# A change to a kernel

A Trainium2 kernel in Tile. Each change is traced through the code before it is run; then its result is given, and at the end why.

## The inputs

From the reference program:

~~~python
D_MODEL = 1024
BATCH = 1
SEQ = 256
DEPTH = 2
HEAD_DIM = 64
GROUP_WIDTH = D_MODEL // 2
GROUP_HEADS = GROUP_WIDTH // HEAD_DIM
RW_HEADS = GROUP_HEADS
RW_DIM = GROUP_WIDTH
DECAY_LORA = 64
AAA_LORA = 64
GATE_LORA = 128
RW_GN_EPS = 64e-5
MLA_HEADS = GROUP_HEADS
MLA_NOPE = HEAD_DIM
MLA_ROPE = HEAD_DIM // 2
MLA_V = HEAD_DIM
MLA_Q_RANK = D_MODEL // 4
MLA_KV_RANK = D_MODEL // 8
FOX_HEADS = GROUP_HEADS
FOX_DIM = GROUP_WIDTH
MOBA_HEADS = GROUP_HEADS
MOBA_DIM = GROUP_WIDTH
MOBA_BLOCK = 256
MOBA_TOPK = 3
MOBA_Q_CHUNK = 32
Q_BLOCK = 128
ROPE_THETA = 10000.0
NORM_EPS = 1e-6
D_FF = 256 * ((8 * D_MODEL // 3 + 255) // 256)
N_EXPERTS = 8
TOP_K = 2
D_EXPERT = 7 * D_MODEL // 2
RW_SIZES = (RW_DIM, RW_DIM, RW_DIM, DECAY_LORA, AAA_LORA, GATE_LORA)
RW_COLS = sum(RW_SIZES)
MLA_SIZES = (MLA_Q_RANK, MLA_KV_RANK, MLA_ROPE)
IN0_COLS = RW_COLS + sum(MLA_SIZES)
FOX_SIZES = (FOX_DIM, FOX_DIM, FOX_DIM, FOX_HEADS)
FOX_COLS = sum(FOX_SIZES)
def setup_inputs(seed: int = 0) -> dict:
    key = jax.random.key(seed)
    ks = iter(jax.random.split(key, 40))
    D = D_MODEL
    def nrm(shape, scale):
        return scale * jax.random.normal(next(ks), shape, jnp.float32)
    def gain(n):
        return 1.0 + nrm((n,), 0.05)
    return {
        'x': nrm((BATCH, SEQ, D), 1.0),
        'norm_mix_0': gain(D),
        'w_in_0': nrm((D, IN0_COLS), D ** -0.5),
        'shift_mu_0': jax.random.uniform(next(ks), (RW_COLS,), jnp.float32, 0.2, 0.8),
        'rw_w0_0': jax.random.uniform(next(ks), (RW_DIM,), jnp.float32, -6.0, -1.0),
        'rw_w2_0': nrm((DECAY_LORA, RW_DIM), DECAY_LORA ** -0.5),
        'rw_a0_0': nrm((RW_DIM,), 0.1),
        'rw_a2_0': nrm((AAA_LORA, RW_DIM), AAA_LORA ** -0.5),
        'rw_g2_0': nrm((GATE_LORA, RW_DIM), GATE_LORA ** -0.5),
        'rw_kk_0': 0.85 + nrm((RW_DIM,), 0.05),
        'rw_ka_0': 1.0 + nrm((RW_DIM,), 0.05),
        'rw_rk_0': nrm((RW_HEADS, HEAD_DIM), 0.1),
        'rw_lnx_g_0': gain(RW_DIM),
        'rw_lnx_b_0': nrm((RW_DIM,), 0.02),
        'mla_qnorm_0': gain(MLA_Q_RANK),
        'mla_wuq_0': nrm((MLA_Q_RANK, MLA_HEADS * (MLA_NOPE + MLA_ROPE)), MLA_Q_RANK ** -0.5),
        'mla_kvnorm_0': gain(MLA_KV_RANK),
        'mla_wukv_0': nrm((MLA_KV_RANK, MLA_HEADS * (MLA_NOPE + MLA_V)), MLA_KV_RANK ** -0.5),
        'w_out_0': nrm((MIX0_OUT, D), MIX0_OUT ** -0.5),
        'norm_ffn_0': gain(D),
        'ffn_wg_0': nrm((D, D_FF), D ** -0.5),
        'ffn_wu_0': nrm((D, D_FF), D ** -0.5),
        'ffn_wd_0': nrm((D_FF, D), D_FF ** -0.5),
        'norm_mix_1': gain(D),
        'w_in_1': nrm((D, IN1_COLS), D ** -0.5),
        'fox_bf_1': 3.0 + nrm((FOX_HEADS,), 0.5),
        'w_out_1': nrm((MIX1_OUT, D), MIX1_OUT ** -0.5),
        'norm_ffn_1': gain(D),
        'router_1': nrm((D, N_EXPERTS), D ** -0.5),
        'moe_wg_1': nrm((N_EXPERTS, D, D_EXPERT), D ** -0.5),
        'moe_wu_1': nrm((N_EXPERTS, D, D_EXPERT), D ** -0.5),
        'moe_wd_1': nrm((N_EXPERTS, D_EXPERT, D), D_EXPERT ** -0.5),
        'final_norm': gain(D),
    }
def setup_inputs(seed=0):
    import zlib
    import numpy as np
    out = dict(_drawn_inputs(seed))
    spreads = {}
    factors = {'rw_lnx_b_0': 4.024, 'mla_qnorm_0': 3.06}
    for name, (base, spread) in spreads.items():
        noise = np.random.default_rng([zlib.crc32(name.encode()), seed]).standard_normal(out[name].shape)
        drawn = base * np.exp(spread * noise) if base else spread * noise
        out[name] = __import__('jax').numpy.asarray(drawn.astype(out[name].dtype))
    for name, factor in factors.items():
        out[name] = (out[name] * factor).astype(out[name].dtype)
    return out
~~~

## The kernel

This version passes the check below. Parts that the changes do not touch are left out, as marked.

~~~python
import math
from contextlib import ExitStack, contextmanager
import numpy as np
import concourse.bass as bass
import concourse.tile as tile
from concourse import mybir
from concourse.bass import ds
F32 = mybir.dt.float32
F32R = mybir.dt.float32r
BF = mybir.dt.bfloat16
I32 = mybir.dt.int32
I16 = mybir.dt.int16
# ... lines 13 to 23 left out
DE = 3584
NFC = DE // 512
# ... lines 26 to 36 left out
def _consts():
# ... lines 38 to 40 left out
    same = p[:, None] // 64 == p[None, :] // 64
# ... lines 42 to 64 left out
    k = {"fold": np.concatenate([np.eye(64), np.eye(64)]).astype(f),
         "place": np.broadcast_to(np.array(PLACE, f), (128, 8)).copy(),
         "number": np.broadcast_to(e.astype(f), (128, 8)).copy()}
    return c, d, k, np.concatenate(msk, 1)
_CST, _CSL, _CSK, _MSK = _consts()
# ... lines 70 to 78 left out
_VOFF = {}
# ... lines 80 to 84 left out
def build(tc, I, out, dbg=None, upto=99):
    with ExitStack() as es:
        _build(tc, tc.nc, es, I, out, dbg or {}, upto)
def _build(tc, nc, es, I, out, dbg, upto):
    const = es.enter_context(tc.tile_pool(name="const", bufs=1))
# ... lines 90 to 94 left out
    def right(stack, name, bufs):
        return stack.enter_context(tc.tile_pool(name=name, bufs=bufs, side="right", reuse_waits="tile"))
# ... lines 97 to 106 left out
    def ps(shape, name, tag="ps"):
        return banks[tag].tile(shape, F32, name=name, tag=tag)
    @contextmanager
    def in_order(start=None):
        traced = nc.cur_bb.bb.instructions
        start = len(traced) if start is None else start
# ... lines 113 to 123 left out
    def load_pieces(src, n, piece, mid=None):
        raws = []
        for j in range(0, n, piece):
# ... lines 127 to 129 left out
            raws.append(raw[:, :w])
            if len(raws) == 2 and mid is not None:
# ... lines 132 to 138 left out
    def split_raw(raw):
# ... lines 140 to 142 left out
        split_to(hi[:, :w], lo[:, :w], raw)
        return hi[:, :w], lo[:, :w]
    def split_to(hi, lo, src):
        nc.scalar.copy(out=hi, in_=src)
        nc.vector.tensor_tensor(out=lo, in0=src, in1=hi.bitcast(F32), op=OP.subtract)
    def mm3(o, a, b, start, stop):
        nc.tensor.matmul(o, lhsT=a[0], rhs=b[0], start=start, stop=False)
        nc.tensor.matmul(o, lhsT=a[1], rhs=b[0], start=False, stop=False)
        nc.tensor.matmul(o, lhsT=a[0], rhs=b[1], start=False, stop=stop)
# ... lines 152 to 154 left out
    ident = const.tile([128, 128], F32, name="ident")
    csk = const.tile([128, NCSK], F32, name="csk")
    before = ExitStack()
# ... lines 158 to 161 left out
    def gain(k, n=D, t=None, o=0, eng=None):
        g = t if t is not None else b4([128, D], "gain")
# ... lines 164 to 178 left out
    def preload(func, after=None):
        after = eps if after is None else after.bitcast(F32)
        nc.scalar.activation(dummy, after, func, bias=eps, scale=0.0)
# ... lines 182 to 187 left out
    def late_consts(pool):
# ... lines 189 to 193 left out
        nc.gpsimd.tensor_copy(identb, ident)
# ... lines 195 to 198 left out
    class Blocks:
        def __init__(self, n, name, alloc):
            self.t = [(alloc([128, 4, S], name + "h", F32R), alloc([128, 4, S], name + "l", F32R))
                      for _ in range(-(-n // 4))]
# ... lines 203 to 210 left out
    half = (slice(0, 512), slice(512, 1024))
    def rsqrt(y, x, t):
        nc.vector.tensor_scalar(t.bitcast(I32), x.bitcast(I32), 1, None, op0=OP.logical_shift_right)
        nc.vector.tensor_scalar(y.bitcast(I32), t.bitcast(I32), -1.0, float(0x5F3759DF), op0=OP.mult, op1=OP.add)
        for _ in range(3):
# ... lines 216 to 218 left out
    def rstd(tb, junk, mid=None):
        ss = small.tile([128, 2], F32, name="ss", bufs=4)
        for q in range(2):
            o = junk[:, half[q % (junk.shape[-1] // 512)]]
            nc.scalar.activation(o, h[:, tb, half[q]], AF.Square, accum_out=ss[:, q:q + 1])
        if mid is not None:
# ... lines 225 to 228 left out
        if mid is None:
            nc.vector.reciprocal(rs, rs)
        return rs
    class Norm:
# ... lines 233 to 237 left out
        def scale(self, tb, q):
            c = half[q]
            nc.vector.scalar_tensor_tensor(self.t[tb][:, c], h[:, tb, c], self.rs, self.g[:, c],
                                           op0=OP.mult, op1=OP.mult)
        def transpose(self, tb, q, tag="ps"):
            pt = ps([128, 4, 128], "pt", tag)
            for k in range(4):
                kb = 4 * q + k
                nc.tensor.transpose(pt[:, k, :], self.t[tb][:, kb * 128:(kb + 1) * 128], ident)
            return pt
        def block(self, tb, q, tag="ps"):
            hi, lo = self.u.four(q, tok(tb))
            split_to(hi, lo, self.transpose(tb, q, tag))
    class First:
# ... lines 252 to 254 left out
        def split(self, i):
# ... lines 256 to 258 left out
            nc.scalar.copy(out=hi, in_=raw)
# ... lines 260 to 262 left out
        def run(self, N, sink, tag="ps", at=2):
            acc = [ps([128, self.n], "tp", tag) for _ in range(2)]
            for j, (i, tb) in enumerate(((0, 0), (1, 0), (2, 0), (0, 1), (1, 1), (2, 1), (3, 0), (3, 1))):
                if j == at:
                    for q in range(2):
                        N.block(1, q)
                if i not in self.w:
                    self.split(i)
                tok_step(acc, N.u, self.w[i], self.n, i, tb)
                if i == 3:
                    sink(tb, acc[tb])
    def ring_gain(k):
        return gain(k, t=wraw.tile([128, D], F32, name="raw", tag="raw"))
    def norm_tiles(stack, t=None):
        up = right(stack, "u", 4)
        if t is None:
            tp = right(stack, "un", 2)
            t = [tp.tile([128, D], F32, name="un") for _ in range(2)]
# ... lines 281 to 293 left out
    def last_down(dp, hook, N, first, ptag):
        hook.append(lambda: first and N.block(0, 0, ptag))
        for step in dp:
            if step == "tail":
# ... lines 298 to 300 left out
            if step == "first":
                break
# ... lines 303 to 308 left out
        run(dp)
# ... lines 310 to 317 left out
    def attention(att, qT, kT, vtok, scale, res, tags):
# ... lines 319 to 321 left out
        y = [b4([128, NH, 64], "yt") for _ in range(2)]
        for hh in range(NH):
# ... lines 324 to 334 left out
            nc.vector.tensor_reduce(mx[:, 0:1], sc[:, 0:128], axis=AX.X, op=OP.max)
            nc.vector.tensor_reduce(mx[:, 1:2], sc[:, 128:384], axis=AX.X, op=OP.max)
# ... lines 337 to 345 left out
            for b in range(3):
                nc.tensor.transpose(pt[:, b * 128:(b + 1) * 128], P[:, b * 128:(b + 1) * 128], ident)
            PT = att.tile([128, 384], F32, name="PTs")
            if j % 2:
                nc.scalar.copy(out=PT, in_=pt)
# ... lines 351 to 364 left out
        for tb in range(2):
            pt = ps([128, 4, 128], "pt", tP)
            yf = y[tb].rearrange("p h v -> p (h v)")
            for k in range(4):
                nc.tensor.transpose(pt[:, k, :], yf[:, k * 128:(k + 1) * 128], ident)
            hi, lo = y_.four(0, tok(tb))
            split_to(hi, lo, pt)
            yield
        res.append(y_)
    def down_proj(src, nk, y, func=None, tag="acc", hook=(), ahead=0):
# ... lines 375 to 380 left out
        acc = [[ps([128, 512], "acc", tag) for _ in range(2)] for _ in range(2)]
        steps = [(k, tb) for k in range(nk - tail) for tb in range(2)]
        steps += [(k, tb) for tb in range(2) for k in range(nk - tail, nk)]
        for k, tb in steps:
# ... lines 385 to 387 left out
            if k == nk - tail and tb == 0 and func is not None:
                preload(func, y(nk - 1)[0][:, 0:1])
            for q in range(2):
                c = half[q]
                mm3(acc[tb][q], a, (w[k][0][:, c], w[k][1][:, c]), k == 0, k == nk - 1)
# ... lines 393 to 400 left out
    def tok_step(acc, u, w, n, i, tb):
        for k in range(2):
            kb = 2 * i + k
            c = slice(k * n, (k + 1) * n)
            mm3(acc[tb], u(kb, tok(tb)), (w[0][:, c], w[1][:, c]), kb == 0, kb == 7)
    due = []
    def tok_proj(src, n, u, sink, tag="ps"):
        sp = stream(src, 8 * n, piece=2 * n)
        acc = [ps([128, n], "tp", tag) for _ in range(2)]
        w = {}
        for i, tb in ((0, 0), (1, 0), (0, 1), (1, 1), (2, 0), (2, 1), (3, 0), (3, 1)):
# ... lines 412 to 420 left out
    def col_proj(src, nb, m, u, sink):
        sp = stream(src, nb * 8 * m, piece=8 * m)
        for j in range(nb):
            wh, wl = sp(j)
            a = ps([m, S], "cp")
            for kb in range(8):
                s = slice(kb * m, (kb + 1) * m)
                mm3(a, (wh[:, s], wl[:, s]), u(kb), kb == 0, kb == 7)
            sink(j, a)
            yield
    def run(*gens):
        gens = list(gens)
        while gens:
            for g in list(gens):
                if next(g, "end") == "end":
                    gens.remove(g)
    def first_steps(gen, n):
        for _ in range(n):
            next(gen)
            yield
    def spread(gen, every, fill):
        for n, _ in enumerate(gen):
            if n % every == every - 1:
                next(fill, None)
        run(fill)
    def chain(*gens):
        for g in gens:
            yield from g
    def rope(alloc, dst, src, tab, d, tb, nh):
        co = tab[:, tb, None, 0:d].to_broadcast([128, nh, d])
        a, b = (alloc("rope", nh * d).rearrange("p (h d) -> p h d", d=d) for _ in range(2))
        hd = d // 2
        nc.vector.tensor_tensor(out=a, in0=src, in1=co, op=OP.mult)
        nc.vector.tensor_tensor(out=b[:, :, 0:hd], in0=src[:, :, hd:d],
                                in1=tab[:, tb, None, d:d + hd].to_broadcast([128, nh, hd]), op=OP.mult)
        nc.vector.tensor_tensor(out=b[:, :, hd:d], in0=src[:, :, 0:hd],
                                in1=tab[:, tb, None, d + hd:2 * d].to_broadcast([128, nh, hd]), op=OP.mult)
        nc.vector.tensor_tensor(out=dst, in0=a, in1=b, op=OP.add)
    with ExitStack() as l0:
        set_banks(l0, ps=4, pp0=2, pp1=2)
# ... lines 461 to 473 left out
        nc.sync.dma_start(ident, I["ident"])
# ... lines 475 to 477 left out
        N = Norm(g0, [b4([128, D], "un") for _ in range(2)], b4)
# ... lines 479 to 490 left out
        mo = _VOFF["mu"][0]
        nc.vector.tensor_scalar(omu, vec[:, mo:mo + 14], -1.0, 1.0, op0=OP.mult, op1=OP.add)
# ... lines 493 to 506 left out
        sg, aa, gg, Pt, iP, kn, bb, k2, sq = ({} for _ in range(9))
# ... lines 508 to 535 left out
        def decay(b):
            L = b1("L")
# ... lines 538 to 544 left out
        def keys(bs):
            a = ps([128, 2, 2, 2], "nn")
            for i, b in enumerate(bs):
# ... lines 548 to 556 left out
            for tb in range(2):
                nc.tensor.transpose(t[:, tok(tb)], rn[:, tb].rearrange("p a b -> p (a b)"), ident)
            rT = b1("rT")
            nc.scalar.copy(out=rT[0:4], in_=t)
            yield
            for i, b in enumerate(bs):
# ... lines 563 to 573 left out
        Y, bonus, mv = {}, {}, {}
# ... lines 575 to 580 left out
        def pair(p):
# ... lines 582 to 587 left out
            bd = [blockdiag("bdx", bufs=6)[:, 0] for _ in range(3)]
# ... lines 589 to 594 left out
            for s in halves:
                nc.scalar.copy(out=bV[s, :, s], in_=c4(v[s]))
                for w in range(2):
                    nc.scalar.copy(out=bCR[s, w, :, s], in_=KR[s, :, w, :])
            G = [rt.tile([128, 2, 4, 128], F32, name=f"G{w}") for w in range(2)]
            for w, lh in enumerate((bB, bK)):
# ... lines 601 to 611 left out
            nc.gpsimd.tensor_copy(U, ident[:, None, :].to_broadcast([128, 4, 128]))
# ... lines 613 to 620 left out
            X = rt.tile([128, 4, 128], F32, name="X")
            nc.gpsimd.memset(X, 0.0)
# ... lines 623 to 626 left out
            for w, lh in enumerate((bB, bK, bV)):
                g = ps([128, 4, 128], "tk", pp)
                for c in range(4):
                    nc.tensor.transpose(g[:, c, :], lh[:, c, :], ident)
                if w < 2:
                    nc.scalar.copy(out=tk[w], in_=g)
                else:
                    for s in halves:
                        nc.scalar.copy(out=vs[s], in_=g[s, :, s])
            yield
            for lv in range(1, 6):
# ... lines 638 to 641 left out
                g = ps([128, 4, 128], "X", pp)
                for c in range(4):
                    nc.tensor.matmul(g[:, c, :], lhsT=An[:, c, :], rhs=T[:, c, :], start=True, stop=True)
                nc.scalar.copy(out=part(X, lv, 0), in_=part(g, lv, 0))
                yield
                g = ps([128, 4, 128], "dU", pp)
                for c in range(4):
                    nc.tensor.matmul(g[:, c, :], lhsT=X[:, c, :], rhs=U[:, c, :], start=True, stop=True)
# ... lines 650 to 658 left out
            Y[p] = b1("Y")
            mv[p] = rt.tile([128, 4, 2], F32, name="mv")
            Sp = None
            for c in range(4):
# ... lines 663 to 667 left out
                nc.scalar.copy(out=W, in_=w_)
# ... lines 669 to 686 left out
                y_ = ps([128, 64], "Y", pp)
# ... lines 688 to 691 left out
                nc.scalar.copy(out=c4(Y[p])[:, c, :], in_=y_)
                bn = rt.tile([128, 6], F32, name="bn")
                nc.vector.bn_stats(bn, c4(Y[p])[:, c, :])
# ... lines 695 to 699 left out
        def finish(p, table=False):
            if not ya:
                ya.append(Blocks(4, "ya", b4))
            Yc = c4(Y[p])
# ... lines 704 to 718 left out
            for c in range(4):
                nc.tensor.transpose(g[:, c, :], bd[:, c, :], ident)
# ... lines 721 to 727 left out
            split_to(hi, lo, y_)
# ... lines 729 to 733 left out
        def lat_sink(tb, acc):
# ... lines 735 to 743 left out
            nc.scalar.copy(out=kr[:, tb, :], in_=acc[:, 384:416])
        def lat_T():
            for tb in range(2):
                pt = ps([128, 3, 128], "pt")
                for k in range(3):
                    nc.tensor.transpose(pt[:, k, :], lat[tb][:, k * 128:(k + 1) * 128], ident)
                split_to(lat_[0][:, :, tok(tb)], lat_[1][:, :, tok(tb)], pt)
                yield
        def mla():
# ... lines 753 to 756 left out
            def heads_T(w, src):
                for g in range(2):
                    t = qkT[w, g] = b4([128, 4, S], "qkT")
                    for hp in range(2):
                        pt = ps([96, 2, 2, 128], "qkT")
                        for hh in range(2):
                            for tb in range(2):
                                nc.tensor.transpose(pt[:, hh, tb, :], src[tb][:, 4 * g + 2 * hp + hh, :], ident)
                        (nc.scalar.copy if hp % 2 else nc.vector.tensor_copy)(
# ... lines 766 to 769 left out
            q_ = [b4([128, NH, 96], "qtok") for _ in range(2)]
            for tb in range(2):
                qf = q_[tb].rearrange("p h d -> p (h d)")
                for o, n in ((0, 512), (512, 256)):
                    a = ps([128, n], "mq")
                    for k in range(2):
                        mm3(a, lt(k, tb), (uq[k][0][:, o:o + n], uq[k][1][:, o:o + n]), k == 0, k == 1)
                    nc.scalar.copy(out=qf[:, o:o + n], in_=a)
                rope(b1, q_[tb][:, :, 64:96], q_[tb][:, :, 64:96], tab, 32, tb, NH)
                yield
            yield from heads_T(0, q_)
            ukh, ukl = stream(I["mla_w"][:, 1536:2560], 1024)(0)
            k_ = [b4([128, NH, 96], "ktok") for _ in range(2)]
            vt = b4([128, 2, NH, 64], "vtok")
            for tb in range(2):
                for g in range(2):
                    a = ps([128, 4, 128], "mk")
                    s = slice(g * 512, (g + 1) * 512)
                    mm3(a.rearrange("p h d -> p (h d)"), lt(2, tb), (ukh[:, s], ukl[:, s]), True, True)
                    nc.scalar.copy(out=k_[tb][:, 4 * g:4 * g + 4, 0:64], in_=a[:, :, 0:64])
# ... lines 790 to 794 left out
            yield from heads_T(1, k_)
            yield from attention(att, lambda hh, tb: qkT[0, hh // 4][0:96, hh % 4, tok(tb)],
# ... lines 797 to 800 left out
        with in_order(mark):
            first.run(N, lat_sink, at=3)
        late_consts(rt)
        proj = col_proj(w0s[:, 0:14336], 14, 128, u, rw_sink)
        for _ in range(4):
            next(proj)
        gates()
        next(proj)
# ... lines 809 to 811 left out
        for _ in range(3):
            next(proj)
            next(ky)
        def more():
            next(proj)
            yield
            next(proj)
# ... lines 819 to 822 left out
            for _ in range(3):
                next(proj)
                next(ky)
                yield
            out_gates()
            yield from proj
        def lockstep(pairs, *fills):
            pairs = list(pairs)
            n = 0
            while pairs:
                for g in list(pairs):
                    if next(g, "end") == "end":
                        pairs.remove(g)
                for fill, start in fills:
                    if n >= start:
                        next(fill, None)
# ... lines 839 to 851 left out
        end = [finish(2, True), finish(3, True)]
        with in_order(mark):
            for step in "ffoooofofofofo":
                if step == "o":
                    next(out_, None)
                else:
                    next(end[0], None)
                    end.reverse()
# ... lines 860 to 865 left out
        N = Norm(ring_gain("norm_ffn_0"), *norm_tiles(u0))
        first, _ = last_down(out_, hook, N, (I["ffn_gu"][:, 0:4096], 512), "pp1")
# ... lines 868 to 870 left out
    with ExitStack() as l0:
        set_banks(l0, ps=4, acc=4)
# ... lines 873 to 876 left out
        held = {}
        def gu_tok_sink(i):
            def sink(tb, acc):
# ... lines 880 to 885 left out
                pt = ps([128, 4, 128], "pt")
                for k in range(4):
                    nc.tensor.transpose(pt[:, k, :], hm[:, k * 128:(k + 1) * 128], ident)
                hi, lo = hid.four(0, tok(tb))
                split_to(hi, lo, pt)
            return sink
        def gu_sink(j, acc):
# ... lines 893 to 900 left out
            split_to(hi, lo, hm)
        with in_order(mark):
            first.run(N, gu_tok_sink(0), "acc")
        run(tok_proj(I["ffn_gu"][:, 4096:8192], 512, u, gu_tok_sink(1), "acc"))
        run(col_proj(I["ffn_gu"][:, 8192:], 2 * (NFB - 4), 128, u, gu_sink))
        u0.close()
        wraw0 = right(es, "wraw0", NRAW0)
# ... lines 908 to 914 left out
        N = Norm(ring_gain("norm_mix_1"), *norm_tiles(l1, [t[:, tb] for tb in range(2)]))
# ... lines 916 to 928 left out
    with l1:
        mp = right(l1, "fox", 1)
        set_banks(psl1, ps=4, S=2, P=1, O=1)
# ... lines 932 to 946 left out
        fz = [b4([NH, 4, S], "fz") for _ in range(2)]
# ... lines 948 to 968 left out
        def q_sink(j, acc):
            nc.scalar.copy(out=qz[0][0:64, 2 * j, :], in_=acc[0:64])
            nc.scalar.copy(out=qz[0][64:128, 2 * j + 1, :], in_=acc[64:128])
# ... lines 972 to 974 left out
        def v_sink(i):
            def sink(tb, acc):
                nc.scalar.copy(out=vts[i][:, tb].rearrange("p h v -> p (h v)"), in_=acc)
# ... lines 978 to 983 left out
        def qk_sink(w):
            def sink(tb, acc):
# ... lines 986 to 989 left out
                def turned():
                    pt = ps([128, 4, 128], "pt")
                    for k in range(4):
                        nc.tensor.transpose(pt[:, k, :], rf[:, k * 128:(k + 1) * 128], ident)
                    t = tok(tb)
                    if w:
                        nc.scalar.copy(out=kT[:, :, t], in_=pt)
                    else:
                        zz = qz[1].rearrange("p (j i) s -> p j i s", i=2)
                        nc.scalar.copy(out=zz[0:64, :, 0, t], in_=pt[0:64])
                        nc.scalar.copy(out=zz[64:128, :, 1, t], in_=pt[64:128])
                due.append(turned)
            return sink
        ring = [wraw0] * NRAW0
        def load(src, eng=None):
            p = ring.pop(0)
            ring.append(p)
            if p is wraw:
                return stream(src, 2048)
            raw = a8([128, 2048], "mraw") if p is a8p else p.tile([128, 2048], F32, name="mraw", tag="mraw")
# ... lines 1010 to 1012 left out
        def load_early():
            early.append(load(I["moe"][0, 0, len(early)]))
        yc, yd = [], []
        with in_order(mark):
            first.run(N, v_sink(0))
        load_early()
        load_early()
        run(col_proj(w1s[:, 0:64], 1, 8, u, f_sink))
        run(col_proj(w1s[:, 64:4160], 4, 128, u, q_sink))
        load_early()
        run(col_proj(w1s[:, 4160:8256], 4, 128, u, k_sink))
# ... lines 1024 to 1036 left out
    N = Norm(ring_gain("norm_ffn_1"), [t[:, tb] for tb in range(2)])
    for kb in range(8):
        nc.gpsimd.tensor_scalar(rw[:, kb, :], rw[:, kb, :], V("nf", kb), None, op0=OP.mult)
# ... lines 1040 to 1058 left out
    def turn(tb, q, copy):
        pt = ps([128, 4, 128], "pt", "S")
        for k in range(4):
            nc.tensor.transpose(pt[:, k, :], h[:, tb, (4 * q + k) * 128:(4 * q + k + 1) * 128], ident)
        copy(out=tT[:, tb, 4 * q:4 * q + 4], in_=pt)
    def logits(tb, ks):
        for kb in ks:
            nc.tensor.matmul(lg[tb][:, 0, :], lhsT=tT[:, tb, kb, :], rhs=rw[:, kb, :], start=kb == 0, stop=kb == 7)
    def gained(tb):
        for c in half:
            nc.gpsimd.tensor_tensor(out=N.t[tb][:, c], in0=h[:, tb, c], in1=N.g[:, c], op=OP.mult)
    def scaled(tb):
        for c in half:
# ... lines 1072 to 1074 left out
    def top2(tb, between=None):
# ... lines 1076 to 1082 left out
        if between is not None:
# ... lines 1084 to 1089 left out
    def slots1():
# ... lines 1091 to 1096 left out
        set_banks(es, ps=3, gu=2, hT=1, Y=2)
# ... lines 1098 to 1106 left out
    def gates():
        nc.vector.tensor_reduce(gm[:, :, 0], L, axis=AX.X, op=OP.max)
        nc.vector.tensor_tensor(out=comb, in0=L, in1=gm[:, :, 0:1].to_broadcast([128, 2, NE]), op=OP.subtract)
        for tb in range(2):
            nc.scalar.activation(comb[:, tb], comb[:, tb], AF.Exp, scale=scales[tb])
        yield
        preload(AF.Silu, comb[:, 0, 0:1])
        nc.vector.tensor_tensor(out=comb, in0=comb, in1=mb, op=OP.mult)
        nc.vector.tensor_reduce(gm[:, :, 1], comb, axis=AX.X, op=OP.add)
        nc.vector.reciprocal(gm[:, :, 1], gm[:, :, 1])
        nc.vector.tensor_tensor(out=comb, in0=comb, in1=gm[:, :, 1:2].to_broadcast([128, 2, NE]), op=OP.mult)
        yield
        yield from turns()
    def sq8(ap):
        return ap.rearrange("p (i j) -> p i j", i=NE)
    def turns():
        nc.vector.tensor_copy(first_, cnt)
        nc.vector.tensor_scalar(first_[:, 0:1], cnt[:, 0:1], 1024.0, None, op0=OP.add)
        t = mt.tile([128, 256], F32, name="sel", bufs=1)
        cmp_ = t[:, 0:128].rearrange("p (w i j) -> p w i j", w=2, i=NE)
        turn_of = sq8(t[:, 128:192])
        lower(sq8(t[:, 192:256]))
        cj, ci = first_[:, None, :].to_broadcast([128, NE, NE]), first_[:, :, None].to_broadcast([128, NE, NE])
        nc.vector.tensor_tensor(out=cmp_[:, 0], in0=cj, in1=ci, op=OP.is_gt)
        nc.vector.tensor_tensor(out=cmp_[:, 1], in0=cj, in1=ci, op=OP.is_equal)
        yield
        nc.vector.tensor_tensor(out=cmp_[:, 1], in0=cmp_[:, 1], in1=sq8(t[:, 192:256]), op=OP.mult)
        nc.vector.tensor_reduce(place, cmp_.rearrange("p w i j -> p i w j"), axis=AX.XY, op=OP.add)
        nc.vector.tensor_tensor(out=turn_of, in0=place[:, None, :].to_broadcast([128, NE, NE]),
                                in1=C("place")[:, :, None].to_broadcast([128, NE, NE]), op=OP.is_equal)
        yield
        nc.vector.tensor_tensor(out=cmp_[:, 0], in0=turn_of, in1=C("number")[:, None, :].to_broadcast([128, NE, NE]), op=OP.mult)
        nc.vector.tensor_reduce(which, cmp_[:, 0], axis=AX.X, op=OP.add)
        nc.vector.tensor_copy(idx, which)
        yield
        for dst, src in ((rank_t, rank), (comb_t, comb)):
            nc.vector.tensor_tensor(out=cmp_, in0=turn_of[:, None].to_broadcast([128, 2, NE, NE]),
                                    in1=src[:, :, None, :].to_broadcast([128, 2, NE, NE]), op=OP.mult)
            nc.vector.tensor_reduce(dst, cmp_, axis=AX.X, op=OP.add)
            yield
        nc.vector.tensor_scalar(room, place, NLARGE - 0.5, 64.0, op0=OP.is_lt, op1=OP.mult)
        nc.vector.tensor_scalar(room, room, 64.0, None, op0=OP.add)
        nc.vector.tensor_tensor(out=first_, in0=cnt, in1=room, op=OP.subtract)
        nc.vector.tensor_reduce(overi, first_, axis=AX.X, op=OP.max)
        for s in range(1, NE):
            turn_reg[s] = nc.values_load(idx[0:1, s:s + 1], engines=[mybir.EngineType.SP], min_val=0, max_val=NE - 1,
                                         skip_runtime_bounds_check_because="one-hot sum of 0 to 7")
        yield
    turn_reg = {}
    gf = [None]
    def experts(kinds, late=None, hook=None):
        X, SEL = {}, {}
        side = [iter(())]
        last = len(kinds) - 1
        deferred = []
        def after(n, f):
            deferred.append([n, f])
        def tick():
            for d in list(deferred):
                d[0] -= 1
                if d[0] == 0:
                    deferred.remove(d)
                    d[1]()
        def weights(e, fc, j):
            if late is None or e == 0:
                return I["moe"][e, fc, j]
            return I["moe"][ds(turn_reg[e], 1), fc, j].rearrange("o p n -> (o p) n")
        def col(e, w):
            t = (rank, comb) if late is None or e == 0 else (rank_t, comb_t)
            return lambda tb: t[w][:, tb, e:e + 1]
        def dispatch(e, late=None):
            large = kinds[e] == "L"
            sel = mt.tile([128, 2, 128], F32, name="sel", bufs=1)
            rk = col(e, 0)
            def pick(tb):
                if large:
                    nc.vector.tensor_scalar(sel[:, tb, :], iota, rk(tb), None, op0=OP.is_equal)
                else:
                    nc.vector.tensor_scalar(sel[:, tb, :].rearrange("p (a b) -> p a b", a=2),
                                            iota[:, None, 0:64].to_broadcast([128, 2, 64]), rk(tb), None,
                                            op0=OP.is_equal)
            def gather(q, k, tb):
                c = slice((4 * q + k) * 128, (4 * q + k + 1) * 128)
# ... lines 1190 to 1202 stand in the diff
                        nc.tensor.matmul(pt[:, kb, :], lhsT=N.t[tb][:, kb * 128:(kb + 1) * 128], rhs=sel[:, tb, 0:64],
# ... lines 1204 to 1211 stand in the diff
                    for q in range(2):
                        pts[q] = ps([128, 4, 128], "xT")
                        for k in range(4):
                            gather(q, k, 0)
                            if (q, k) == (1, 1):
                                next(late)
                    pick(1)
                    next(late, None)
# ... lines 1220 to 1240 stand in the diff
                if fc + 1 < NFC:
                    units += [(e, fc + 1, j) for j in range(4)]
                elif e < last:
                    units += [(e + 1, 0, j) for j in range(4)]
                units += [(e, fc, j) for j in (4, 5)]
        raws, ready = [(sp, i) for sp in early for i in range(2)], []
        del units[:len(early)], early[:]
        def load_unit(eng=None):
            sp = load(weights(*units.pop(0)), eng)
            raws.extend((sp, i) for i in range(2))
        def run_ahead(n=1 + AHEAD):
            while len(ready) < n and (raws or units):
                if not raws:
                    load_unit()
                    if not units:
                        gf[0] = gain("final_norm", t=wraw.tile([128, D], F32, name="raw", tag="raw"), eng=nc.sync)
                sp, i = raws.pop(0)
                ready.append(sp(i))
# ... lines 1259 to 1267 stand in the diff
            sums = {}
            for w in range(2):
# ... lines 1270 to 1288 stand in the diff
            sgt = mt.tile([128, 512], F32, name="msg", bufs=1)
            nc.scalar.activation(sgt, acc[0], AF.Silu)
            if end:
                preload(AF.Sqrt)
            nc.vector.tensor_tensor(out=sgt, in0=sgt, in1=acc[1], op=OP.mult)
            return sgt
        def fold(sums, end):
            H = mt.tile([128, 4, 128], F32R, name="mhh")
            t = mt.tile([128, 512], F32, name="mhl").rearrange("p (w f t) -> p w f t", w=2, f=4)
            pt = []
            def turned():
                pt.append(ps([128, 2, 4, 64], "hT", "hT"))
                for w in range(2):
                    for f in range(4):
                        nc.tensor.matmul(pt[0][:, w, f, :], lhsT=sums[w][:, f * 128:(f + 1) * 128], rhs=C("fold"),
                                         start=True, stop=True)
            def silu():
# ... lines 1306 to 1315 stand in the diff
            for f in range(4):
                nc.tensor.transpose(pt[:, f, :], sgt[:, f * 128:(f + 1) * 128], ident)
            hi = mt.tile([128, 4, 128], F32R, name="mhh")
            lo = mt.tile([128, 4, 128], F32R, name="mhl")
            split_to(hi, lo, pt)
            return hi, lo
        def down(e, fc, hd, Y, nx, every=0):
            large = kinds[e] == "L"
            turn = nx is not None and kinds[e if fc + 1 < NFC else e + 1] == "L"
            for f in range(4):
# ... lines 1326 to 1350 stand in the diff
                for q in range(2):
                    c = half[q]
                    a = ps([128, 512], "cmb")
                    nc.tensor.matmul(a, lhsT=sT[:, tb, :], rhs=yh[:, c], start=True, stop=False)
                    nc.tensor.matmul(a, lhsT=sT[:, tb, :], rhs=yl[:, c], start=False, stop=True)
                    nc.vector.scalar_tensor_tensor(h[:, tb, c], a, cb(tb), h[:, tb, c], op0=OP.mult, op1=OP.add)
                    for _ in range(3):
                        yield
        if late is not None:
            for _ in range(NRAW2):
                load_unit()
            load_unit(nc.gpsimd)
            for n in range(PRE):
                run_ahead(n + 1)
                yield
        run(dispatch(0, late))
        run_ahead()
        hd = gate_up(0, 0)
        def turned():
            nonlocal hd
            yield
            hd = hidden_T(hd)
        side[0] = turned()
        for e in range(len(kinds)):
            Y = [ps([128, 512], "Y", "Y") for _ in range(2)]
            for fc in range(NFC):
                if fc + 1 < NFC:
                    nx = gate_up(e, fc + 1)
                elif e < last:
# ... lines 1380 to 1398 stand in the diff
    last = 99
    for n, step in enumerate(out_):
        if step == "tail":
            mark = len(nc.cur_bb.bb.instructions)
        if step == "first":
            gained(0)
            scales[0] = rstd(0, junk)
            last = n
        if n == last + 1 and PRE:
            next(moe)
        if step is None and n == last + 2:
            for q in range(2):
                turn(0, q, nc.scalar.copy)
    gained(1)
    if PRE > 1:
        next(moe)
    def keep_warm(n):
        t = ps([128, 512], "warm", "ps")
        for _ in range(n):
            nc.tensor.matmul(t, lhsT=onesb, rhs=onesb[:, None, :].to_broadcast([128, 4, 128]), start=True, stop=True)
    logits(0, range(4))
    keep_warm(1)
    turn(1, 0, nc.scalar.copy)
    turn(1, 1, nc.vector.tensor_copy)
    keep_warm(1)
    logits(0, range(4, 8))
    top2(0)
    lg[1] = ps([128, 1, NE], "lg", "S")
    logits(1, range(6))
    nc.tensor.matmul(lg[0][:, 1, :], lhsT=trib, rhs=mb[:, 0], start=True, stop=True)
    logits(1, range(6, 8))
    slots(0, lg[0][:, 1])
    l1l.close()
    before.close()
    mt = left(es, "moet", 2)
    mo = left(es, "moe", 1)
    wraw3 = left(es, "wraw3", NRAW3)
    ring[:0] = [wraw] * (NWRAW // 2) + [a8p] + [wraw3] * NRAW3
    dump("h3", h)
    if upto <= 3:
        return
    if upto <= 4:
        return
    ov = out.rearrange("(t p) d -> p t d", p=128)
    def final():
        ot = [wraw.tile([128, D], F32, name="raw", tag="raw") for _ in range(2)]
        for tb in range(2):
            r = small.tile([128, 1], F32, name="rf", bufs=4)
            nc.scalar.activation(ot[tb], h[:, tb], AF.Square, accum_out=r)
            nc.scalar.activation(r, r, AF.Sqrt, bias=eps, scale=1.0 / D)
            nc.vector.reciprocal(r, r)
            for q in range(2):
                c = half[q]
                nc.vector.scalar_tensor_tensor(ot[tb][:, c], h[:, tb, c], r, gf[0][:, c], op0=OP.mult, op1=OP.mult)
                nc.sync.dma_start(ov[:, tb, c], ot[tb][:, c])
    with in_order(mark):
        run(moe)
        final()
    rv = nc.values_load(overi[0:1, 0:1])
    with tc.If(rv > 0):
        for tb in range(2):
            nc.vector.tensor_tensor(out=rank[:, tb], in0=rank[:, tb], in1=room, op=OP.subtract)
        run(experts("L" * NE))
        final()
    with tc.If(rv > 128):
        nc.vector.tensor_scalar(rank, rank, -128.0, None, op0=OP.add)
        run(experts("L" * NE))
        final()
def _cols(w, m=128):
    k, n = w.shape
    return w.reshape(k // 128, 128, n // m, m).transpose(1, 2, 0, 3).reshape(128, -1)
def _rows(w):
    k, n = w.shape
    return w.reshape(k // 128, 128, n).transpose(1, 0, 2).reshape(128, -1)
def layout(a):
    a = {k: np.asarray(v) for k, v in a.items()}
    f = np.float32
    w = a["w_in_0"]
    rk = [w[:, i * 512:(i + 1) * 512] for i in range(3)]
    blk = [w[:, 1536:1664], w[:, 1664:1792]]
    for i, b in ((1, 0), (1, 1), (0, 0), (2, 0), (0, 1), (2, 1), (1, 2), (1, 3), (0, 2), (2, 2), (0, 3), (2, 3)):
        blk.append(rk[i][:, b * 128:(b + 1) * 128])
# ... lines 1481 to 1501 left out
    moe = np.empty((NE, NFC, 6, 128, 2048), f)
    for i, n in enumerate(("moe_wg_1", "moe_wu_1")):
        v = a[n].reshape(NE, 2, 4, 128, NFC, 512).transpose(0, 4, 1, 3, 2, 5)
        moe[:, :, 2 * i:2 * i + 2] = v.reshape(NE, NFC, 2, 128, 2048)
    v = a["moe_wd_1"].reshape(NE, NFC, 2, 2, 128, D).transpose(0, 1, 2, 4, 3, 5)
    moe[:, :, 4:6] = v.reshape(NE, NFC, 2, 128, 2048)
    r = dict(x=a["x"].reshape(S, D), vec=vec, w_in_0=w_in_0, lora=lora,
# ... lines 1509 to 1512 left out
             ident=np.eye(128, dtype=f), cmask=_MSK, norm_mix_0=a["norm_mix_0"], norm_ffn_0=a["norm_ffn_0"], norm_mix_1=a["norm_mix_1"],
# ... lines 1514 to 1516 left out
def kernel(**inputs):
    import concourse.bacc as bacc
    from concourse.bass_utils import run_bass_kernel_spmd
    arrays = layout(inputs)
    nc = bacc.Bacc("TRN2", target_bir_lowering=False, num_devices=1)
    I = {k: nc.dram_tensor(f"in_{k}", v.shape, mybir.dt.from_np(v.dtype), kind="ExternalInput").ap()
# ... lines 1523 to 1528 left out
~~~

## The check

Each version is built for the chip and then run in the instruction-level simulator with its race detector on. The run must end, and the outputs must be finite and agree with the reference within bounds. A version can fail by a data race, a semaphore race, a deadlock, NaN or inf, wrong values, a read of memory that it has not written, or a refusal by the build. The simulator fills memory that was never written with NaN and refuses most reads of bytes that still belong to an earlier tile. Tile gives a tile its slot at its first write; tiles of one tag take their slots in the order in which the code first writes them, while other ready work may be reordered; a deadlock over slots is found when the kernel is built. The race detector takes semaphore waits and drains, with what follows from them, as order. Queue order serves between TensorE's matmuls and transposes, except in the row-tile case below; on another engine it does not order a compute instruction's write after an earlier compute instruction's read, whatever the distance. It also counts as data races, when nothing orders them, two engines on one PSUM bank and 32-partition quadrant, reads included; two matmuls from different row tiles of one tiling mode into one bank and quadrant; and two Pool instructions in which different Q7 cores both read or both write the same 16 partitions, the cores being counted from each operand's start partition. A wait on an engine's compute instruction covers its earlier compute instructions. Most reads of SBUF or PSUM bytes last written under another tensor's name are refused, padding included.

## Change 1, to the kernel above

~~~diff
--- before.py
+++ after.py
@@ -1190,13 +1190,23 @@
                 nc.tensor.matmul(pts[q][:, k, :], lhsT=N.t[tb][:, c], rhs=sel[:, tb, :],
                                  start=tb == 0 and (k == 0 or late is None), stop=tb == 1 and (k == 3 or late is None))
             pts = {}
+            def parts(q):
+                if q == 0:
+                    X[e] = mo.tile([128, 2, 8, 128], F32R, name="x")
+                split_to(X[e][:, 0, 4 * q:4 * q + 4], X[e][:, 1, 4 * q:4 * q + 4], pts[q])
+            def turned():
+                pt = ps([128, 2, 128], "selT")
+                for tb in range(2):
+                    nc.tensor.transpose(pt[:, tb, :], sel[:, tb, :], ident)
+                yield
+                sT = SEL[e] = mt.tile([128, 2, 128], F32R, name="sT")
+                nc.scalar.copy(out=sT, in_=pt)
+                yield
             pick(0)
             if late is None:
                 pick(1)
             yield
-            x = X[e] = mo.tile([128, 2, 8, 128], F32R, name="x")
             if not large:
-                X[e] = x[:, 0]
                 pt = ps([128, 8, 64], "xT")
                 for kb in range(8):
                     for tb in range(2):
@@ -1204,8 +1214,12 @@
                                          start=tb == 0, stop=tb == 1)
                     if kb % 2:
                         yield
-                split_to(x[:, 0, :, 0:64], x[:, 0, :, 64:128], pt)
-                yield
+                yield from turned()
+                yield "parts"
+                for _ in range(2):
+                    yield
+                X[e] = mo.tile([128, 2, 8, 128], F32R, name="x")[:, 0]
+                split_to(X[e][:, :, 0:64], X[e][:, :, 64:128], pt)
             else:
                 if late is not None:
                     next(late)
@@ -1220,21 +1234,20 @@
                 for q in range(2):
                     if late is None:
                         pts[q] = ps([128, 4, 128], "xT")
-                    pt = pts[q]
                     for k in range(4):
                         if late is None:
                             gather(q, k, 0)
                         gather(q, k, 1)
-                        if k == 1:
+                        if k % 2:
                             yield
-                    split_to(x[:, 0, 4 * q:4 * q + 4], x[:, 1, 4 * q:4 * q + 4], pt)
-                    yield
-            pt = ps([128, 2, 128], "selT")
-            for tb in range(2):
-                nc.tensor.transpose(pt[:, tb, :], sel[:, tb, :], ident)
-            sT = SEL[e] = mt.tile([128, 2, 128], F32R, name="sT")
-            nc.scalar.copy(out=sT, in_=pt)
-            yield
+                    if late is not None:
+                        parts(q)
+                yield from turned()
+                if late is None:
+                    yield "parts"
+                    for q in range(2):
+                        yield
+                        parts(q)
         units = [(0, 0, j) for j in range(4)]
         for e in range(len(kinds)):
             for fc in range(NFC):
@@ -1259,9 +1272,12 @@
         def piece():
             run_ahead()
             return ready.pop(0)
-        def mm2(o, a, b, start, stop):
-            nc.tensor.matmul(o, lhsT=a, rhs=b[0], start=start, stop=False)
-            nc.tensor.matmul(o, lhsT=a, rhs=b[1], start=False, stop=stop)
+        def products(large, terms):
+            for o, a, b, start, stop in terms:
+                for i, x in enumerate(a if large else (a,)):
+                    nc.tensor.matmul(o, lhsT=x, rhs=b[0], start=start and i == 0, stop=False)
+            for o, a, b, start, stop in terms:
+                nc.tensor.matmul(o, lhsT=a[0] if large else a, rhs=b[1], start=False, stop=stop)
         def gate_up(e, fc):
             large = kinds[e] == "L"
             acc = []
@@ -1270,19 +1286,19 @@
                 a = ps([128, 512], "gu", "gu")
                 for i in range(4):
                     wh, wl = piece()
+                    terms = []
                     for k in range(2):
                         kb = 2 * i + k
                         c = slice(k * 512, (k + 1) * 512)
-                        if large:
-                            mm3(a, (X[e][:, 0, kb, :], X[e][:, 1, kb, :]), (wh[:, c], wl[:, c]), kb == 0, kb == 7)
-                        else:
-                            mm2(a, X[e][:, kb, :], (wh[:, c], wl[:, c]), kb == 0, kb == 7)
+                        x = (X[e][:, 0, kb, :], X[e][:, 1, kb, :]) if large else X[e][:, kb, :]
+                        terms.append((a, x, (wh[:, c], wl[:, c]), kb == 0, kb == 7))
+                    products(large, terms)
                     tick()
                     next(side[0], None)
                 acc.append(a)
                 if not large:
                     t = sums[w] = mt.tile([128, 512], F32, name=("msg", "mhl")[w], **({} if w else {"bufs": 1}))
-                    after(1, lambda t=t, a=a: nc.scalar.copy(out=t, in_=a))
+                    after(1 if (e, fc) == (last, NFC - 1) else 3, lambda t=t, a=a: nc.scalar.copy(out=t, in_=a))
             end = (e, fc) == (last, NFC - 1)
             if not large:
                 return fold(sums, end)
@@ -1306,10 +1322,12 @@
                 nc.scalar.activation(t[:, 0], pt[0][:, 0], AF.Silu)
                 if end:
                     preload(AF.Sqrt)
+            def times():
                 nc.vector.tensor_tensor(out=t[:, 1], in0=t[:, 0], in1=pt[0][:, 1], op=OP.mult)
-            after(2, turned)
-            after(3, silu)
-            after(4, lambda: split_to(H[:, :, 0:64], H[:, :, 64:128], t[:, 1]))
+            def parts():
+                split_to(H[:, :, 0:64], H[:, :, 64:128], t[:, 1])
+            for n, f in zip((2, 3, 3, 4) if end else (4, 8, 8, 11), (turned, silu, times, parts)):
+                after(n, f)
             return H
         def hidden_T(sgt):
             pt = ps([128, 4, 128], "hT", "hT")
@@ -1326,25 +1344,21 @@
                 wh, wl = piece()
                 if turn and f == (3 if (e, fc) != (last, NFC - 2) else 2):
                     nx = hidden_T(nx)
-                for q in range(2):
-                    c = half[q]
-                    start, stop = fc == 0 and f == 0, fc == NFC - 1 and f == 3
-                    if large:
-                        mm3(Y[q], (hd[0][:, f, :], hd[1][:, f, :]), (wh[:, c], wl[:, c]), start, stop)
-                    else:
-                        mm2(Y[q], hd[:, f, :], (wh[:, c], wl[:, c]), start, stop)
-                    if every:
-                        next(side[0], None)
+                x = (hd[0][:, f, :], hd[1][:, f, :]) if large else hd[:, f, :]
+                products(large, [(Y[q], x, (wh[:, half[q]], wl[:, half[q]]), fc == 0 and f == 0, fc == NFC - 1 and f == 3)
+                                 for q in range(2)])
+                for _ in range(every):
+                    next(side[0], None)
                 tick()
             return nx
-        def combine(e, Y):
+        def combine(e, Y, wait):
             yh, yl = mo.tile([128, D], F32R, name="yh"), mo.tile([128, D], F32R, name="yl")
             for q in range(2):
+                for _ in range(wait if q == 0 else 2):
+                    yield
                 c = half[q]
                 split_to(yh[:, c], yl[:, c], Y[q])
-                yield
-                if q == 0:
-                    yield
+            yield
             sT = SEL[e]
             cb = col(e, 1)
             for tb in range(2):
@@ -1380,19 +1394,22 @@
                     nx = gate_up(e + 1, 0)
                 else:
                     nx = None
-                swap = fc == NFC - 2 and e < last
-                if swap:
+                if fc == NFC - 3 and e < last:
+                    side[0] = nxt = dispatch(e + 1)
+                    hd = down(e, fc, hd, Y, nx, 2)
+                    for step in nxt:
+                        if step == "parts":
+                            break
+                    side[0] = iter(())
+                elif fc == NFC - 2 and e < last:
                     side[0] = nxt
-                hd = down(e, fc, hd, Y, nx, swap)
-                if swap:
-                    run(side[0])
-                if fc == 3 and e < last:
-                    nxt = dispatch(e + 1)
-                    next(nxt)
+                    hd = down(e, fc, hd, Y, nx, 1)
+                    run(nxt)
+                else:
+                    hd = down(e, fc, hd, Y, nx)
                 if (e, fc) == (0, 1) and hook is not None:
                     side[0] = hook()
-            side[0] = combine(e, Y)
-            next(side[0])
+            side[0] = combine(e, Y, 3 if e < last else 0)
         run(side[0])
     ring[:0] = [wraw2] * NRAW2 + [a8p]
     moe = experts(KIND, slots1(), gates)
~~~

### Trace

**1. The hunks in order.**
- Dispatch head: new `parts(q)` makes `X[e]` (pool `mo`, tag "x") at q == 0 and splits `pts[q]`. New `turned()` makes the "selT" PSUM tile and `SEL[e]` (`mt`, "sT").
- Small branch: four gather yields, then `turned()`, `yield "parts"`, two yields, then the tile "x" and its split.
- Large branch: yields at k = 1 and 3. `parts(q)` is inline if `late` is set, otherwise it follows `turned()` and `yield "parts"`.
- `mm3`/`mm2` become `products`, which emits all `b[0]` terms and then all `b[1]` terms.
- `gate_up`: the "gu" to `sums` copy is delayed by 3 ticks, or 1 at the end.
- `fold`: delays become 4, 8, 8, 11, or 2, 3, 3, 4 at the end.
- `down`: `every` becomes a count of side steps per f.
- `combine`: gains a `wait`, and its splits of Y move.
- Main loop: dispatch of e+1 starts at fc == NFC-3 = 4, is meant to stop at "parts", and resumes at fc = 5.

**2. `products` in `gate_up`.** Does the regrouping damage the accumulation? For i = 0, large, the order into bank a is: x0hi·w0hi with start=True, x0lo·w0hi, x1hi·w1hi, x1lo·w1hi, x0hi·w0lo, x1hi·w1lo. Only the first has start, because the k = 1 term carries `kb == 0` False. For i = 3, `kb == 7` is False for k = 0 and True for k = 1, so stop is on the last matmul. The same three products are summed. A middle i has neither flag.

**3. `products` in `down`.** The terms go to Y[0] and Y[1], two tiles of tag "Y" and so two banks. At fc = 0, f = 0 each bank gets its own start on its first matmul. A start clears bits only in its own bank and quadrants, so neither disturbs the other. For a small expert, `(a,)` gives one product with `b[0]` and one with `b[1]`, as `mm2` did.

**4. Delays of a small expert.** Are the hidden values ready for their reader? Copy w = 0 fires on the third tick of w = 1's loop. Copy w = 1 fires on tick 3 of the following `down`. `turned` comes on tick 4 of that `down`, after both copies. `silu` and `times` come at tick 8, the fourth tick of the next `gate_up`, and `parts` at 11, its seventh. The reader `down` starts after tick 12. `silu` was appended before `times`, so they fire in that order. Both "gu" banks have been read before the next `gate_up` opens them. At the end, only 4 ticks remain before the reader, and 4 is the longest delay, so H is written by then.

**5. Tags "msg", "mhl", "hT".** "msg" (bufs=1) is written at tick 3 of w = 1 and read by the transposing matmuls at `down` tick 4. Its next writer is a `gate_up` later. The "mhl" tiles are first written as sums[1], then t, then the next sums[1]; each is dead before the third needs its slot. "hT" is held from tick 4 to 8, and `hidden_T` of a large neighbour falls at f = 3 of a different `down`.

**6. `combine`.** With wait 3, the first three calls only yield. Call 4 splits Y[0] and call 6 splits Y[1]. `gate_up(e+1, 1)` makes 8 calls before `down(e+1, 0)` opens the new Y tiles, so the reads come ahead of the slot's reuse. The remaining steps end during the later `gate_up` calls, before fc = 4 replaces `side[0]`.

**7. Where does the dispatch stop?** At fc = 4 the main loop runs `gate_up(e, 5)`, sets `side[0] = nxt = dispatch(e + 1)`, and calls `down(e, fc, hd, Y, nx, 2)`. That makes 2 calls for each of 4 f, so 8 calls. No call primes the generator beforehand.
- Large, late None: call 1 yields after the picks; 2 and 3 are q0 at k = 1 and 3; 4 and 5 are q1; 6 and 7 are the yields in `turned()`; call 8 returns "parts".
- Small: call 1; calls 2 to 5 at kb = 1, 3, 5, 7; 6 and 7 in `turned()`; call 8 returns "parts".

In both kinds the eighth call, at f = 3, is `next(side[0], None)`, which discards the value. The marker is consumed there.

**8. What the stop loop then does.** `for step in nxt: if step == "parts": break` begins with call 9. Large: call 9 yields None, call 10 runs `parts(0)` and yields None, call 11 runs `parts(1)` and the generator ends. Small: calls 9 and 10 yield None, and call 11 creates "x" and runs its split. The break is never taken. At fc = 5 `nxt` is exhausted, so nothing is left for the intended place.

**9. Consequence for slot "x".** `mo = left(es, "moe", 1)` gives one slot for tag "x". The new X[e+1] is therefore first written in code before fc = 5 runs `gate_up(e, 6)`, which still reads X[e]. X[e] is released only after all its accessors, those matmuls included. So the ScalarE copy and the VectorE subtract of X[e+1] must wait for `gate_up(e, 6)`. In the old code the split stood after that `gate_up`.

**10. Can `gate_up(e, 6)` finish first?** It takes 8 pieces. Each comes through `run_ahead`, and a piece split is a copy on ScalarE and a subtract on VectorE through `split_to`. At most the pieces already in `ready` precede the X[e+1] split in code; AHEAD stands in a left-out line. `run(moe)` stands inside `with in_order(mark)`, whose body is left out too, though its name and use say it keeps the traced order on ScalarE and TensorE. With that order, ScalarE stands at the X[e+1] copy, which waits for TensorE. TensorE waits for weight pieces whose splits stand behind that copy. That is a cycle, unless AHEAD covers all eight pieces. Were reordering free, the weight splits could overtake the copy and nothing would be stuck.

**11. Other tiles of the dispatch.** "sT" has two slots: SEL[e] awaits `combine(e)` and SEL[e+1] takes the other, SEL[e-1] having been used up by then. Two "xT" and one "selT" make three "ps" tiles for three banks. `turned()` reads `sel` written by both picks. The PSUM reads by ScalarE or VectorE go into SBUF, which is legal.

**12. Weighing.** Arithmetic, delays and PSUM use close. The open fault is the off-by-one on the marker: eight calls consume eight yields, "parts" among them, and the one-slot "x" is claimed before its last reader is traced. With the in-order region, that forecasts a slot deadlock found at build. The remaining doubt is what the hidden `in_order` and AHEAD allow.

Verdict before the run: it deadlocks (chance of passing: 14 in 100).

### Result

The version deadlocked.

~~~text
DeadlockException: Deadlock detected!
Tile x_6945 (needed by I-6946, InstTensorCopy from kernel.py::146) is waiting for a slot of tag 'x' (without tag= or offset=, a tile's tag is its name) of pool 'moe' (bufs=1); all of that tag's slots are held by x_6032.
Tile mraw_7346 (needed by I-7347, InstDMACopy from kernel.py::1010) is waiting for a slot of tag 'mraw' (without tag= or offset=, a tile's tag is its name) of pool 'wraw0' (bufs=4); all of that tag's slots are held by mraw_6949, mraw_6971, mraw_6994, mraw_7328.
If the tiles on a line above must be live at the same time, raise bufs= for their tag or give some of them another tag.
  line 1542, in kernel: with tile.TileContext(nc) as tc:
~~~

## Trying a fix

Steps 7 to 9 hold: the eighth call eats "parts". Copy I-6946 then claims one-slot tag 'x' for x_6945 while x_6032 awaits gate_up(e, 6); the full 'mraw' ring of 'wraw0' follows. The head iterator itself must stop at the marker, for either kind.

~~~diff
--- before.py
+++ after.py
@@ -1396,9 +1396,13 @@
                     nx = None
                 if fc == NFC - 3 and e < last:
-                    side[0] = nxt = dispatch(e + 1)
+                    nxt = dispatch(e + 1)
+                    def head(gen):
+                        for step in gen:
+                            if step == "parts":
+                                return
+                            yield
+                    side[0] = head(nxt)
                     hd = down(e, fc, hd, Y, nx, 2)
-                    for step in nxt:
-                        if step == "parts":
-                            break
+                    run(side[0])
                     side[0] = iter(())
                 elif fc == NFC - 2 and e < last:
~~~

The eighth call now ends head and leaves nxt suspended at the marker, so run(side[0]) does nothing more. The first write of the new x moves into down at fc = 5, after the code of gate_up(e, 6), for both kinds. Both xT tiles now stay live across that gate_up; with selT they fill the three "ps" banks, but combine has ended and asks for none. A second fault in the delayed copies or in a left-out line is the remaining risk. Chance of passing: 87 in 100.

The patched version passed the check.

The pass confirms that the slot cycle is gone; it tests no hunk of the change alone, and the patched version was not run on a chip. The patch cures the fault and gives up no part of the change. "Both xT tiles now stay live" is true only of a large expert; a small one has a single "xT" tile. That the full 'mraw' ring follows rests on the left-out body of `in_order`.

## Why change 1 failed

The deciding rule is Tile's: tiles of one tag take their slots in code order, and a slot is freed only after the last accessor of its tile.

Before the change, `dispatch(e + 1)` got one call at fc == 3 and the rest from fc == 5, so its first write of "x" stood in code after `gate_up(e, 6)`.

The link from the waiting copy to the full weight ring runs through the order kept by `in_order(mark)`, and is likely.

On a chip. The build stops while the instructions are being ordered, so no program exists and nothing reaches a chip.

The trace in hindsight. Step 7 decided it: eight calls against eight yields, with "parts" the eighth. Step 8 followed the unbroken loop to its end, and step 9 tied it to the single "x" slot.

Step 10 rested on left-out lines, the body of `in_order` and the value of AHEAD. The result settles the outcome: the version does deadlock, so neither the pieces already split nor any reordering rescued it. The message adds what step 10 did not name, the four held `mraw` slots. The patched version passed with the delays, `products` and `combine` unaltered, in line with steps 2 to 6.

To carry over. When a generator yields a stop marker and a fixed number of `next` calls runs before the loop that looks for it, count yields against calls for each branch. If the marker can be swallowed, check which tile is then first written before the last reader of the tile whose slot it needs is traced, and whether that reader depends on work ordered behind the write.
